# A change to a kernel

A Trainium2 kernel in Tile for eight cores. Each change is traced through the code before it is run; then its result is given, and at the end why.

## The inputs

From the reference program:

~~~python
D_MODEL = 2048
BATCH = 1
SEQ = 256
DEPTH = 1
PLE_DIM = 256
SC_WIDTH = D_MODEL // 2
SC_KERNEL = 3
CF_WIDTH = D_MODEL // 2
CF_KERNEL = 31
GLA_HEADS = 4
GLA_KEY_DIM = D_MODEL // 2
GLA_VAL_DIM = D_MODEL
GLA_DK = GLA_KEY_DIM // GLA_HEADS
GLA_DV = GLA_VAL_DIM // GLA_HEADS
GLA_GATE_RANK = 16
GLA_GATE_NORMALIZER = 16.0
GLA_CHUNK = 64
D_FF = -(-8 * D_MODEL // (3 * 256)) * 256
EPS = 1e-6
IN_SPLITS = (SC_WIDTH, SC_WIDTH, SC_WIDTH,
             CF_WIDTH, CF_WIDTH,
             GLA_KEY_DIM, GLA_KEY_DIM, GLA_VAL_DIM,
             GLA_VAL_DIM, GLA_GATE_RANK,
             D_MODEL, D_MODEL, D_MODEL)
IN_COLS = sum(IN_SPLITS)
kernel_name = "hybrid_conv_conformer_gla_trunk"
_drawn_inputs = setup_float32
def setup_float32(seed: int = 0) -> dict:
    key = jax.random.key(0)
    ks = jax.random.split(key, 24)
    nrm = lambda k, shape, scale: jax.random.normal(k, shape, jnp.float32) * scale
    gain = lambda k, shape: 1.0 + 0.05 * jax.random.normal(k, shape, jnp.float32)
    L = DEPTH
    return {
        "x": nrm(ks[0], (BATCH, SEQ, D_MODEL), 1.0),
        "p": nrm(ks[1], (DEPTH, BATCH, SEQ, PLE_DIM), 1.0),
        "g_mix": gain(ks[2], (L, D_MODEL)),
        "w_in": nrm(ks[3], (L, D_MODEL, IN_COLS), D_MODEL ** -0.5),
        "sc_conv_w": nrm(ks[4], (L, SC_KERNEL, SC_WIDTH), SC_KERNEL ** -0.5),
        "sc_conv_b": nrm(ks[5], (L, SC_WIDTH), 0.01),
        "w_sc_out": nrm(ks[6], (L, SC_WIDTH, D_MODEL), SC_WIDTH ** -0.5),
        "cf_conv_w": nrm(ks[7], (L, CF_KERNEL, CF_WIDTH), CF_KERNEL ** -0.5),
        "cf_conv_b": nrm(ks[8], (L, CF_WIDTH), 0.01),
        "cf_ln_g": gain(ks[9], (L, CF_WIDTH)),
        "cf_ln_b": nrm(ks[10], (L, CF_WIDTH), 0.01),
        "w_cf_out": nrm(ks[11], (L, CF_WIDTH, D_MODEL), CF_WIDTH ** -0.5),
        "w_gla_gk": nrm(ks[12], (L, GLA_GATE_RANK, GLA_KEY_DIM), GLA_GATE_RANK ** -0.5),
        "b_gla_gk": nrm(ks[13], (L, GLA_KEY_DIM), 0.01),
        "g_gla_norm": gain(ks[14], (L, GLA_DV)),
        "w_gla_out": nrm(ks[15], (L, GLA_VAL_DIM, D_MODEL), GLA_VAL_DIM ** -0.5),
        "w_o": nrm(ks[16], (L, D_MODEL, D_MODEL), D_MODEL ** -0.5),
        "g_ffn": gain(ks[17], (L, D_MODEL)),
        "w_gate_up": nrm(ks[18], (L, D_MODEL, 2 * D_FF), D_MODEL ** -0.5),
        "w_down": nrm(ks[19], (L, D_FF, D_MODEL), D_FF ** -0.5),
        "g_ple": gain(ks[20], (L, D_MODEL)),
        "w_ple_gate": nrm(ks[21], (L, D_MODEL, D_MODEL), D_MODEL ** -0.5),
        "w_ple": nrm(ks[22], (L, PLE_DIM, D_MODEL), PLE_DIM ** -0.5),
        "g_final": gain(ks[23], (D_MODEL,)),
    }
def setup_float32(seed=0):
    import zlib
    import numpy as np
    out = dict(_drawn_inputs(seed))
    spreads = {}
    factors = {'sc_conv_b': 21.535,
     'cf_conv_b': 8.0,
     'cf_ln_g': 3.468,
     'cf_ln_b': 33.236,
     'b_gla_gk': 8.0,
     'g_gla_norm': 4.379,
     'g_ple': 30.682,
     'g_ffn': 3.052}
    for name, (base, spread) in spreads.items():
        noise = np.random.default_rng([zlib.crc32(name.encode()), seed]).standard_normal(out[name].shape)
        drawn = base * np.exp(spread * noise) if base else spread * noise
        out[name] = __import__('jax').numpy.asarray(drawn.astype(out[name].dtype))
    for name, factor in factors.items():
        out[name] = (out[name] * factor).astype(out[name].dtype)
    return out
def setup_inputs():
    return {k: jnp.asarray(v).astype(jnp.bfloat16) for k, v in setup_float32(0).items()}
~~~

## The kernel

This version passes the check below. Lines that stand in the diff are not repeated here, as marked.

~~~python
import numpy as np
import concourse.bass as bass
from concourse import mybir
G8 = [list(range(8))]
BF = mybir.dt.bfloat16
F32 = mybir.dt.float32
ACT = mybir.ActivationFunctionType
ALU = mybir.AluOpType
AX = mybir.AxisListType
CORES = ("core_a", "core_b", "hbm")
PAIRS = ("core_a", "core_b")
D = 2048
T = 256
P = 128
KT = D // P
EPS = 1e-6
O_SCB, O_SCC, O_SCX, O_CFA, O_CFG = 0, 1024, 2048, 3072, 4096
O_Q, O_K, O_V, O_G, O_LR = 5120, 6144, 7168, 9216, 11264
O_MA, O_MB, O_MC = 11280, 13328, 15376
SUB = 32
NB = T // SUB
def input_shard_spec():
    return {
        "g_ffn": (None, CORES),
        "g_ple": (None, CORES),
        "g_final": (CORES,),
        "sc_conv_w": (None, None, CORES),
        "sc_conv_b": (None, CORES),
        "cf_conv_w": (None, None, CORES),
        "cf_conv_b": (None, CORES),
        "cf_ln_g": (None, CORES),
        "cf_ln_b": (None, CORES),
        "w_gla_gk": (None, None, PAIRS),
        "b_gla_gk": (None, PAIRS),
        "g_gla_norm": (None, "hbm"),
        "w_sc_out": (None, None, CORES),
        "w_cf_out": (None, None, CORES),
        "w_gla_out": (None, None, CORES),
        "w_o": (None, None, CORES),
        "w_down": (None, None, CORES),
        "w_ple_gate": (None, None, CORES),
        "w_ple": (None, None, CORES),
    }
ET = mybir.EngineType
ORDER = {ET.PE, ET.DVE, ET.Activation}
def kernel(tc, ins, outs):
    nc = tc.nc
    out = outs[0]
    V, S, PE, GP = nc.vector, nc.scalar, nc.tensor, nc.gpsimd
    pid = nc.partition_id()
    head = pid // 2
    w_in = ins["w_in"]
    from contextlib import ExitStack
    with ExitStack() as st:
        cst = st.enter_context(tc.sbuf_pool(name="cst", bufs=1))
        wp = st.enter_context(tc.sbuf_pool(name="wp", bufs=1))
        ap_ = st.enter_context(tc.sbuf_pool(name="act", bufs=1))
        ps = st.enter_context(tc.psum_pool(name="ps", bufs=4))
        pt = st.enter_context(tc.psum_pool(name="pt", bufs=2))
        est = ExitStack()
        ep = est.enter_context(tc.sbuf_pool(name="early", bufs=1))
        tpool = [est.enter_context(tc.sbuf_pool(name="tmpe", bufs=8))]
        nbuf = [2]
        class _TP:
            def tile(self, shape, dt, name, bufs=None):
                n_ = int(np.prod(shape[1:])) * (4 if dt == F32 else 2)
                if bufs == 1:
                    return ep.tile(shape, dt, name=name)
                tag, nb = ("f16", 8) if n_ <= 16 else ("f512", nbuf[0]) if n_ <= 512 else ("f1k", nbuf[0])
                return tpool[0].tile(shape, dt, name=name, tag=tag, bufs=nb)
        tp = _TP()
        def win_slice(off, width, k0=0, k1=KT):
            return w_in[0, k0 * P:k1 * P, bass.ds(off, width)].rearrange("(k p) c -> p k c", p=P)
        def wload(dst, src):
            nc.sync.dma_start(out=dst, in_=src)
        ident_np = np.eye(P, dtype=np.float32)
        tri_np = np.triu(np.ones((P, P), np.float32))
        itab = nc.inline_tensor(ident_np.astype(mybir.dt.np(BF)), name="itab")
        ctab = nc.inline_tensor(np.concatenate([ident_np, tri_np, np.ones((P, P), np.float32)], axis=1), name="ctab")
        identb = cst.tile([P, P], BF, name="identb")
        rows1 = cst.tile([KT, P], BF, name="rows1")
        wgk = cst.tile([17, 256], BF, name="wgk")
# ... lines 83 to 92 stand in the diff
        tri32 = cf32[:, P:2 * P]
        mask0 = cf32[:, P:3 * P]
        ones32 = cf32[:, 2 * P:3 * P]
        onesb = cst.tile([P, P], BF, name="onesb")
        V.memset(onesb[:], 1.0)
        mhalf = cst.tile([P, 4], F32, name="mhalf")
        V.memset(mhalf[:], -0.5)
        NBK = 4
# ... lines 101 to 109 stand in the diff
                       ("ln_g", ins["cf_ln_g"][:, :]), ("ln_b", ins["cf_ln_b"][:, :]),
                       ("gn", ins["g_gla_norm"][0, :].rearrange("(a b) -> a b", b=P)),
                       ("g_ffn", ins["g_ffn"][0, :].rearrange("(a b) -> a b", b=P)),
# ... lines 113 to 122 stand in the diff
        def part(t, off, k, w):
            return t[:, off:off + k * w].rearrange("p (k c) -> p k c", c=w)
        bg0, bg1, bg2, bg3 = big("bg0"), big("bg1"), big("bg2"), big("bg3")
        wlr = cst.tile([P, KT, 16], BF, name="wlr")
        wk, wq, wv = part(bg0, 0, KT, 256), part(bg0, 4096, KT, 256), part(bg0, 8192, KT, 256)
        wcg, wca, wscc, wscx, wscb = [part(bg1, 2048 * i, KT, 128) for i in range(5)]
        wgo, wma, wmb = part(bg2, 0, KT, 256), part(bg2, 4096, KT, 256), part(bg2, 8192, KT, 256)
        wmc, woc, wgla = part(bg3, 0, KT, 256), part(bg3, 4096, KT, 256), part(bg3, 8192, KT, 256)
        wm = [wma, wmb, wmc]
        wload(wlr[:], win_slice(O_LR, 16))
        def load_win(dst, off):
            for k0 in (0, 8):
                wload(dst[:, k0:k0 + 8, :], win_slice(off, dst.shape[2], k0, k0 + 8))
        load_win(wk, head * 256 + O_K)
        load_win(wq, head * 256 + O_Q)
        load_win(wv, pid * 256 + O_V)
        load_win(wcg, pid * 128 + O_CFG)
        load_win(wca, pid * 128 + O_CFA)
        load_win(wscc, pid * 128 + O_SCC)
        load_win(wscx, pid * 128 + O_SCX)
        load_win(wscb, pid * 128 + O_SCB)
        load_win(wgo, pid * 256 + O_G)
        for i, o in enumerate((O_MA, O_MB, O_MC)):
            load_win(wm[i], pid * 256 + o)
        x_own = ep.tile([P, 2, 256], BF, name="x_own")
# ... lines 148 to 157 stand in the diff
        wload(woc[:, 0:8, :], ins["w_sc_out"][0].rearrange("(k p) c -> p k c", p=P))
        wload(woc[:, 8:16, :], ins["w_cf_out"][0].rearrange("(k p) c -> p k c", p=P))
        load_k16(wgla, ins["w_gla_out"])
        bg4 = big("bg4")
        wo, wpg, = part(bg4, 0, KT, 256), part(bg4, 4096, KT, 256)
        load_k16(wo, ins["w_o"])
        def vc(nm, i=0):
            return vec[:, R_[nm] + i:R_[nm] + i + 1]
        def rsqrt(dst, ss, n_, scale):
            t = tp.tile([P, 4], F32, name="rs_t")
            V.tensor_scalar(t[:, :n_], ss, scale, EPS, ALU.mult, ALU.add)
# ... lines 169 to 179 stand in the diff
                dg = tp.tile([P, P], F32, name="dg")
                V.tensor_scalar(dg[:], ident32, c, None, ALU.mult)
                bp = pt.tile([P, P], F32, name="bp", tag="t")
                PE.matmul(bp[:], lhsT=ones32, rhs=dg[:], start=True, stop=True)
                S.copy(dst[:, i * P:(i + 1) * P], bp[:])
        def allgather(dst, src, pat, stream):
            with tc.collective(replica_groups=G8, shared_outs=[dst], sems=1, stream=stream) as cc:
                inc = cc.remote_dma_broadcast_einops(dst, src, remote_sem=cc.sems[0], repeat=pat)
# ... lines 188 to 227 stand in the diff
        def colmm2(w):
            z = ps.tile([P, 2, T], F32, name="zp", tag="m")
            for t_ in range(2):
                colmm(z[:, t_, :], w, t_ * P)
            return z
        lrT = cst.tile([17, T], BF, name="lrT")
        V.memset(lrT[:], 1.0)
        lp = ps.tile([16, T], F32, name="lp", tag="m")
        for k in range(KT):
            PE.matmul(lp[:], lhsT=wlr[:, k, :], rhs=hT[:, k, :], start=(k == 0), stop=(k == KT - 1))
        S.copy(lrT[0:16, :], lp[:])
        kz = ep.tile([P, 2, T], BF, name="kz")
        kps = ps.tile([P, 2, T], F32, name="kps", tag="m")
        colmm(kps[:, 0, :], wk, 0)
        gp = pt.tile([P, 2, T], F32, name="gp", tag="t")
        for t_ in range(2):
            PE.matmul(gp[:, t_, :], lhsT=wgk[:, t_ * P:(t_ + 1) * P], rhs=lrT[:], start=True, stop=True)
        F2 = [P, 2, T]
        ab = ep.tile(F2, F32, name="ab")
        mn = ep.tile(F2, F32, name="mn")
        V.tensor_scalar(mn[:], gp[:], 0.0, None, ALU.min)
        V.scalar_tensor_tensor(ab[:], mn[:], 2.0, gp[:], ALU.mult, ALU.subtract)
        S.activation(ab[:], ab[:], ACT.Exp)
        S.activation(ab[:], ab[:], ACT.Ln, bias=1.0)
        V.tensor_tensor(mn[:], mn[:], ab[:], ALU.subtract)
        zer = ep.tile([P, T], F32, name="zer")
        GP.memset(zer[:], 0.0)
        bcum = ep.tile(F2, F32, name="bcum")
        for t_ in range(2):
            V.tensor_tensor_scan(bcum[:, t_, :], mn[:, t_, :], zer[:], 0.0, ALU.add, ALU.add)
        b4 = bcum[:].rearrange("p t (b s) -> p (t b) s", s=SB)
        ctr = b4[:, :, SB // 2 - 1:SB // 2]
        dd = ep.tile([P, 2 * NBK, SB], F32, name="dd")
        V.tensor_tensor(dd[:], b4, ctr.to_broadcast([P, 2 * NBK, SB]), ALU.subtract)
        V.tensor_scalar(dd[:], dd[:], 960.0, -960.0, ALU.min, ALU.max)
        bc16 = cst.tile([P, 2 * NBK], F32, name="bc16")
        V.tensor_scalar(bc16[:], ctr.rearrange("p a o -> p (a o)"), 1.0 / 16, None, ALU.mult)
        en = ep.tile([P, 2, NBK, SB], BF, name="en")
        S.activation(en[:].rearrange("p t b s -> p (t b s)"), dd[:].rearrange("p b s -> p (b s)"), ACT.Exp, scale=-1.0 / 16)
        eq = ep.tile(F2, BF, name="eq")
        S.activation(eq[:].rearrange("p t s -> p (t s)"), dd[:].rearrange("p b s -> p (b s)"), ACT.Exp, scale=1.0 / 16)
        colmm(kps[:, 1, :], wk, P)
        S.copy(kz[:], kps[:])
        v_ps = pt.tile([P, 64], BF, name="v_ps", tag="t")
        PE.transpose(v_ps[:, :NR], rows[:NR, :], identb[:NR, :NR])
        vec = cst.tile([P, 64], F32, name="vec")
        V.tensor_copy(vec[:, :NR], v_ps[:, :NR])
        for c0 in range(0, CK, 4):
            c1 = min(CK, c0 + 4)
            GP.tensor_tensor(dgw[:, c0:c1, :], identb[:].unsqueeze(1).to_broadcast([P, c1 - c0, P]),
                             vec[:, R_["cf_w"] + c0:R_["cf_w"] + c1].unsqueeze(2).to_broadcast([P, c1 - c0, P]), ALU.mult)
        qps = colmm2(wq)
        Qp = ep.tile(F2, BF, name="Qp")
        V.scalar_tensor_tensor(Qp[:], qps[:], 0.0625, eq[:], ALU.mult, ALU.mult)
        Kd = Kp[:, :, 0:NBK * (T + SB)].rearrange("p t (b j) -> p t b j", j=T + SB)
        V.tensor_tensor(Kd[:, :, :, 0:SB], kz[:].rearrange("p t (b s) -> p t b s", s=SB), en[:], ALU.mult)
        eb = ep.tile([P, 2, NBK, T], BF, name="eb")
        for B in range(1, NBK):
            w_ = B * SB
            for t_ in range(2):
                S.activation(eb[:, t_, B, :w_], bcum[:, t_, :w_], ACT.Exp, scale=-1.0 / 16,
                             bias=bc16[:, t_ * NBK + B:t_ * NBK + B + 1])
            V.tensor_tensor(Kp[:, :, B * T:B * T + w_], kz[:, :, :w_], eb[:, :, B, :w_], ALU.mult)
        vb = ep.tile([P, 2, 256], BF, name="vb")
        vp = ps.tile([P, 2, 256], F32, name="vp", tag="m")
        for h in range(2):
            for k in range(KT):
                PE.matmul(vp[:, h, :], lhsT=hT[:, k, h * P:(h + 1) * P], rhs=wv[:, k, :], start=(k == 0), stop=(k == KT - 1))
        S.copy(vb[:], vp[:])
        P0 = ep.tile([P, T], BF, name="P0")
        P1 = ep.tile([P, P], BF, name="P1")
        s0 = pt.tile([P, T], F32, name="s0", tag="s0", bufs=1)
        s1 = pt.tile([P, P], F32, name="s1", tag="s1", bufs=1)
        for B in range(NBK):
            for t_ in range(2):
                PE.matmul(s0[:, B * SB:(B + 1) * SB], lhsT=Kp[:, t_, B * T:B * T + P],
                          rhs=Qp[:, t_, B * SB:(B + 1) * SB], start=(t_ == 0), stop=(t_ == 1))
        HB = NBK // 2
        for B in range(HB, NBK):
            for t_ in range(2):
                PE.matmul(s1[:, (B - HB) * SB:(B - HB + 1) * SB], lhsT=Kp[:, t_, B * T + P:B * T + 2 * P],
                          rhs=Qp[:, t_, B * SB:(B + 1) * SB], start=(t_ == 0), stop=(t_ == 1))
        V.scalar_tensor_tensor(P0[:], s0[:], 1e30, mask0, ALU.min, ALU.mult)
        V.scalar_tensor_tensor(P1[:], s1[:], 1e30, tri32, ALU.min, ALU.mult)
        cps = ps.tile(F2, F32, name="cps", tag="m")
        colmm(cps[:, 0, :], wcg, 0)
        csig = zer
        S.activation(csig[:], cps[:, 0, :], ACT.Tanh, scale=0.5)
        V.tensor_scalar(csig[:], csig[:], 0.5, 0.5, ALU.mult, ALU.add)
        u_pad = ep.tile([P, CK - 1 + T], BF, name="u_pad")
        V.memset(u_pad[:, 0:CK - 1], 0.0)
        oT = mn
        st6 = cst.tile([P, 6], F32, name="st6")
        sqo = ep.tile(F2, BF, name="sqo")
        op_ = ps.tile(F2, F32, name="op_", tag="m")
        for e in range(2):
            PE.matmul(op_[:, e, :], lhsT=vb[:, 0, e * P:(e + 1) * P], rhs=P0[:], start=True, stop=False)
            PE.matmul(op_[:, e, P:T], lhsT=vb[:, 1, e * P:(e + 1) * P], rhs=P1[:], start=False, stop=True)
        V.tensor_copy(oT[:], op_[:])
        S.activation(sqo[:].rearrange("p e t -> p (e t)"), op_[:].rearrange("p e t -> p (e t)"), ACT.Square)
        colmm(cps[:, 1, :], wca, 0)
        V.tensor_tensor(u_pad[:, CK - 1:], cps[:, 1, :], csig[:], ALU.mult)
        sp = pt.tile([P, 6], F32, name="sp", tag="t")
        for h in range(2):
            for e in range(2):
                PE.matmul(sp[:, 4 + h:5 + h], lhsT=sqo[:, e, h * P:(h + 1) * P], rhs=onesb[:, 0:1], start=(e == 0), stop=(e == 1))
        scps = ps.tile(F2, F32, name="scps", tag="m")
        colmm(scps[:, 0, :], wscc, 0)
        scc = tp.tile([P, T], F32, name="scc", bufs=1)
        S.copy(scc[:], scps[:, 0, :])
        cv = ps.tile([P, T], F32, name="cv", tag="m")
        for j in range(CK):
            PE.matmul(cv[:], lhsT=dgw[:, j, :], rhs=u_pad[:, j:j + T], start=(j == 0), stop=(j == CK - 1))
        cacc = ep.tile([P, T], F32, name="cacc")
        cb = ep.tile(F2, BF, name="cb")
        V.tensor_scalar(cb[:, 0, :], cv[:], vc("cf_b"), None, ALU.add)
        S.activation(cb[:, 1, :], cv[:], ACT.Square, bias=vc("cf_b"))
        V.tensor_scalar(cacc[:], cv[:], vc("cf_b"), None, ALU.add)
        colmm(scps[:, 1, :], wscx, 0)
        s_pad = ep.tile([P, 2 + T], F32, name="s_pad")
        V.memset(s_pad[:, 0:2], 0.0)
        V.tensor_tensor(s_pad[:, 2:], scc[:], scps[:, 1, :], ALU.mult)
        sacc = tp.tile([P, T], F32, name="sacc", bufs=1)
        for h in range(2):
            for q_ in range(2):
                PE.matmul(sp[:, q_ * 2 + h:q_ * 2 + h + 1], lhsT=cb[:, q_, h * P:(h + 1) * P], rhs=onesb[:, 0:1], start=True, stop=True)
        V.tensor_copy(st6[:], sp[:])
        stg = ap_.tile([P, 8, 6], F32, name="stg")
        allgather(stg[:], st6[:], "R p f -> S p R f", "st")
        V.tensor_scalar(sacc[:], s_pad[:, 0:T], vc("sc_w", 0), vc("sc_b"), ALU.mult, ALU.add)
        for j in range(1, 3):
            V.scalar_tensor_tensor(sacc[:], s_pad[:, j:j + T], vc("sc_w", j), sacc[:], ALU.mult, ALU.add)
        bps = ps.tile([P, T], F32, name="bps", tag="m")
        colmm(bps[:], wscb, 0)
        HV = [(0, P), (P, T)]
        msg1 = [ap_.tile([P, 4, P], BF, name=f"msg1_{h}") for h in range(2)]
        for h, (a, b) in enumerate(HV):
            V.tensor_tensor(msg1[h][:, 0, :], sacc[:, a:b], bps[:, a:b], ALU.mult)
        gz = colmm2(wgo)
        th = ab
        S.activation(th[:].rearrange("p e t -> p (e t)"), gz[:].rearrange("p e t -> p (e t)"), ACT.Tanh, scale=0.5)
        V.tensor_scalar(th[:], th[:], 0.5, 0.5, ALU.mult, ALU.add)
        for e in range(2):
# ... lines 371 to 382 stand in the diff
        mu = mr[:, 0:2]
        V.tensor_scalar(mu, cs4[:, 0:2], 1.0 / 1024, None, ALU.mult)
        mu2 = cst.tile([P, 2], F32, name="mu2")
        V.tensor_tensor(mu2[:], mu, mu, ALU.mult)
        var = cst.tile([P, 4], F32, name="var")
        V.scalar_tensor_tensor(var[:, 0:2], cs4[:, 2:4], 1.0 / 1024, mu2[:], ALU.mult, ALU.subtract)
        go2 = cst.tile([P, 2], F32, name="go2")
        V.tensor_reduce(go2[:], stg[:, bass.ds(head * 2, 2), 4:6].rearrange("p r f -> p f r"), AX.X, ALU.add)
        V.tensor_scalar(var[:, 2:4], go2[:], 1.0 / 512, None, ALU.mult)
        rsqrt(mr[:, 2:6], var[:], 4, 1.0)
        B1 = bcast_ps(mr[:, 0:4], "B1")
        B2 = bcast_ps(mr[:, 4:6], "B2")
        for h, (a, b) in enumerate(HV):
            V.tensor_tensor(cacc[:, a:b], cacc[:, a:b], B1[:, a:b], ALU.subtract)
            V.tensor_tensor(cacc[:, a:b], cacc[:, a:b], B1[:, T + a:T + b], ALU.mult)
            V.tensor_scalar(cacc[:, a:b], cacc[:, a:b], vc("ln_g"), vc("ln_b"), ALU.mult, ALU.add)
            ct = tp.tile([P, P], F32, name="ct")
            S.activation(ct[:], cacc[:, a:b], ACT.Tanh, scale=0.5)
# ... lines 401 to 406 stand in the diff
                ev = xe[:, 0:4096].rearrange("p (r s t) -> p r s t", r=8, s=4)
            else:
                ev = xe[:, 4096:8192].rearrange("p (r s t) -> p r s t", r=8, s=4)
            allgather(ev.rearrange("p r s t -> p r (s t)"), msg1[h][:].rearrange("p s t -> p (s t)"),
                      "R p f -> S p R f", f"a{h}")
            y1.append(ev)
        mgate(1)
        xoT = cst.tile([P, 2, T], F32, name="xoT")
        pT = ep.tile([P, 2, T], BF, name="pT")
        for (dst, src) in ((xoT, x_own), (pT, p_sb)):
            for c in range(2):
                xp = pt.tile([P, T], BF, name="xp", tag="t")
# ... lines 419 to 435 stand in the diff
        pid704 = pid * 704
        for k0 in range(0, KT, 4):
# ... lines 438 to 446 stand in the diff
        for b in range(5):
            wload(wdn[:, b * 8:b * 8 + 8, :], wdv[b * P:(b + 1) * P, :, :])
        wload(wdn[0:64, 40:48, :], wdv[640:704, :, :])
        load_k16(wpg, ins["w_ple_gate"])
# ... lines 451 to 457 stand in the diff
                for i in range(3):
                    up = ps.tile([P, P], F32, name="up", tag="m")
                    if i < 2:
                        for r in range(8):
                            PE.matmul(up[:], lhsT=woc[:, i * 8 + r, cs], rhs=ev[:, r, i, :], start=(r == 0), stop=(r == 7))
                    else:
                        for r in range(8):
                            for e in range(2):
                                PE.matmul(up[:], lhsT=wgla[:, r * 2 + e, cs], rhs=ev[:, r, 2 + e, :],
                                          start=(r == 0 and e == 0), stop=(r == 7 and e == 1))
                    ups.append(up)
                t1 = tp.tile([P, P], F32, name="t1")
                t2 = tp.tile([P, P], F32, name="t2")
                V.tensor_tensor(t1[:], ups[0][:], sm[:, 0, c, a:b], ALU.mult)
                V.tensor_tensor(t2[:], ups[1][:], sm[:, 1, c, a:b], ALU.mult)
                V.tensor_tensor(t1[:], t1[:], t2[:], ALU.add)
# ... lines 474 to 497 stand in the diff
            r = tp.tile([P, 1], F32, name="rr")
# ... lines 499 to 521 stand in the diff
                    PE.matmul(fp[:], lhsT=w[:, k, cs], rhs=evb[:, k // 2, (k % 2) * P:(k % 2 + 1) * P],
                              start=(k == 0), stop=(k == KT - 1))
                return fp
            msg4 = lp_.tile([P, 6, P], BF, name=f"msg4_{h}")
            V.memset(msg4[64:128, 5, :], 0.0)
# ... lines 527 to 532 stand in the diff
                    fg = ffmm(wrem, slice(0, P))
                    gsrc, usrc, np_ = fg[0:64, :], fg[64:128, :], 64
                g_ = tp.tile([P, P], F32, name="g_")
                V.tensor_tensor(g_[:np_, :], gsrc, R1[:np_, :], ALU.mult)
                s_ = tp.tile([P, P], F32, name="s_")
                S.activation(s_[:np_, :], g_[:np_, :], ACT.Silu)
                u_ = tp.tile([P, P], F32, name="u_")
                if i < 5:
                    V.tensor_tensor(u_[:], usrc, R1[:], ALU.mult)
                else:
# ... lines 543 to 556 stand in the diff
                for b_ in range(5):
# ... lines 558 to 599 stand in the diff
~~~

## The check

Each version is built for the chip and then run in the instruction-level simulator with its race detector on. The run must end, and the outputs must be finite and agree with the reference within bounds. A version can fail by a data race, a semaphore race, a deadlock, NaN or inf, wrong values, a read of memory that it has not written, or a refusal by the build. The simulator fills memory that was never written with NaN and refuses most reads of bytes that still belong to an earlier tile. Tile gives a tile its slot at its first write; tiles of one tag take their slots in the order in which the code first writes them, while other ready work may be reordered; a deadlock over slots is found when the kernel is built. The race detector takes semaphore waits and drains, with what follows from them, as order. Queue order serves between TensorE's matmuls and transposes, except in the row-tile case below; on another engine it does not order a compute instruction's write after an earlier compute instruction's read, whatever the distance. It also counts as data races, when nothing orders them, two engines on one PSUM bank and 32-partition quadrant, reads included; two matmuls from different row tiles of one tiling mode into one bank and quadrant; and two Pool instructions in which different Q7 cores both read or both write the same 16 partitions, the cores being counted from each operand's start partition. A wait on an engine's compute instruction covers its earlier compute instructions. Most reads of SBUF or PSUM bytes last written under another tensor's name are refused, padding included.

## Change 1, to the kernel above

~~~diff
--- before.py
+++ after.py
@@ -83,10 +83,12 @@
         cf32 = cst.tile([P, 3 * P], F32, name="cf32")
         xe = ap_.tile([P, 4 * D], BF, name="xe")
         x_sb = xe[:, 0:2 * D].rearrange("p (h d) -> p h d", h=2)
-        for h in range(2):
-            nc.sync.dma_start(out=x_sb[:, h, :], in_=ins["x"][0, h * P:(h + 1) * P, :])
         nc.scalar.dma_start(out=identb[:], in_=itab[:])
         nc.scalar.dma_start(out=rows1[:], in_=ins["g_mix"][0, :].rearrange("(a b) -> a b", b=P))
+        for h in range(2):
+            for q_ in range(2):
+                nc.sync.dma_start(out=x_sb[:, h, q_ * 1024:(q_ + 1) * 1024],
+                                  in_=ins["x"][0, h * P:(h + 1) * P, q_ * 1024:(q_ + 1) * 1024])
         nc.scalar.dma_start(out=wgk[0:16, :], in_=ins["w_gla_gk"][0])
         nc.scalar.dma_start(out=wgk[16:17, :], in_=ins["b_gla_gk"][:, :])
         ident32 = cf32[:, 0:P]
@@ -101,9 +103,9 @@
         SB = T // NBK
         KW = NBK * T
         Kp = ep.tile([P, 2, KW + T], BF, name="Kp")
-        GP.memset(Kp[:], 0.0)
         rows = cst.tile([64, P], BF, name="rows")
         R_ = {}
+        rlist = []
         n = 0
         for nm, ap in (("cf_w", ins["cf_conv_w"][0]), ("sc_w", ins["sc_conv_w"][0]), ("sc_b", ins["sc_conv_b"][:, :]),
                        ("cf_b", ins["cf_conv_b"][:, :]),
@@ -113,10 +115,9 @@
                        ("g_ple", ins["g_ple"][0, :].rearrange("(a b) -> a b", b=P))):
             m = ap.shape[0]
             R_[nm] = n
-            nc.gpsimd.dma_start(out=rows[n:n + m, :], in_=ap)
+            rlist.append((n, m, ap))
             n += m
         NR = n
-        nc.gpsimd.dma_start(out=cf32[:], in_=ctab[:])
         BIG = 12288
         def big(nm):
             return wp.tile([P, BIG], BF, name=nm, tag="big", bufs=5)
@@ -148,10 +149,6 @@
         p_sb = ep.tile([P, 2, 256], BF, name="p_sb")
         gfin = cst.tile([P, 256], BF, name="gfin")
         w_ple = cst.tile([P, 2, 256], BF, name="w_ple")
-        nc.gpsimd.dma_start(out=x_own[:], in_=ins["x"][0, :, bass.ds(pid * 256, 256)].rearrange("(h p) c -> p h c", p=P))
-        nc.gpsimd.dma_start(out=p_sb[:], in_=ins["p"][0, 0].rearrange("(h p) c -> p h c", p=P))
-        nc.gpsimd.dma_start(out=gfin[:], in_=ins["g_final"][:].unsqueeze(0).to_broadcast([P, 256]))
-        nc.gpsimd.dma_start(out=w_ple[:], in_=ins["w_ple"][0].rearrange("(k p) c -> p k c", p=P))
         def load_k16(t, src):
             for k0 in (0, 8):
                 wload(t[:, k0:k0 + 8, :], src[0, k0 * P:(k0 + 8) * P, :].rearrange("(k p) c -> p k c", p=P))
@@ -169,11 +166,15 @@
             GP.tensor_tensor(dst, t[:, :n_], mhalf[:, :n_], ALU.pow)
         def bcast_ps(cols, nm):
             n_ = cols.shape[1]
-            dg = dd[:].rearrange("p b s -> p (b s)").rearrange("p (n c) -> p n c", c=P)[:, 0:n_, :]
-            V.tensor_tensor(dg, ident32.unsqueeze(1).to_broadcast([P, n_, P]),
-                            cols.unsqueeze(2).to_broadcast([P, n_, P]), ALU.mult)
+            hl = tp.tile([P, 2, 4], BF, name="hl")
+            V.tensor_copy(hl[:, 0, 0:n_], cols)
+            V.tensor_tensor(hl[:, 1, 0:n_], cols, hl[:, 0, 0:n_], ALU.subtract)
+            dg = dd[:].rearrange("p b s -> p (b s)").bitcast(BF).rearrange("p (i n c) -> p i n c", i=2, c=P)[:, :, 0:n_, :]
             bp = pt.tile([P, n_ * P], F32, name=nm, tag="t")
-            PE.matmul(bp[:], lhsT=ones32, rhs=dg.rearrange("p n c -> p (n c)"), start=True, stop=True)
+            for i in range(2):
+                V.tensor_tensor(dg[:, i], identb[:].unsqueeze(1).to_broadcast([P, n_, P]),
+                                hl[:, i, 0:n_].unsqueeze(2).to_broadcast([P, n_, P]), ALU.mult)
+                PE.matmul(bp[:], lhsT=onesb[:], rhs=dg[:, i].rearrange("p n c -> p (n c)"), start=(i == 0), stop=(i == 1))
             return bp
         def bcast_rows(dst, cols):
             for i, c in enumerate(cols):
@@ -188,40 +189,55 @@
                 cc.wait_inc(cc.sems[0], inc, acquire=[dst])
         ms_ctx = tc.manual_schedule(engines=ORDER)
         ms_ctx.__enter__()
-        gm_ps = pt.tile([P, KT], BF, name="gm_ps", tag="t")
-        PE.transpose(gm_ps[:], rows1[:], identb[:KT, :KT])
+        wps = pt.tile([P, P], F32, name="wps", tag="s0", bufs=1)
+        for _ in range(56):
+            PE.matmul(wps[:], lhsT=onesb[:], rhs=onesb[:], start=True, stop=True)
         gmix = cst.tile([P, KT], F32, name="gmix")
-        S.copy(gmix[:], gm_ps[:])
         hT = ep.tile([P, KT, T], BF, name="hT")
         ss = cst.tile([P, 2, 2], F32, name="ss")
         r0 = cst.tile([P, 2], F32, name="r0")
         dgr = ep.tile([P, 2, P], BF, name="dgr")
         CK = 31
-        dgw = ep.tile([P, CK, P], BF, name="dgw")
-        sqj = dgw[:].rearrange("p k c -> p (k c)")
-        CS = 1152
+        gbuf = ap_.tile([P, 2, 2112], BF, name="gbuf")
+        gflat = gbuf[:].rearrange("p a b -> p (a b)")
+        dgw = gflat[:, 0:CK * P].rearrange("p (k c) -> p k c", c=P)
         rst_ = tp.tile([P, 2], F32, name="rst_", bufs=1)
         rsm = tp.tile([P, 2], F32, name="rsm", bufs=1)
-        for h in range(2):
-            V.scalar_tensor_tensor(sqj[:, CS:D], x_sb[:, h, CS:], 1.0, x_sb[:, h, CS:], ALU.mult, ALU.mult,
-                                   accum_out=ss[:, h, 1:2])
-            S.activation(sqj[:, :CS], x_sb[:, h, :CS], ACT.Square, accum_out=ss[:, h, 0:1])
+        HD = D // 2
+        gm_ps = pt.tile([P, KT], BF, name="gm_ps", tag="t")
+        PE.transpose(gm_ps[:], rows1[:], identb[:KT, :KT])
+        for h in range(2):
+            V.scalar_tensor_tensor(gflat[:, 0:HD], x_sb[:, h, 0:HD], 1.0, x_sb[:, h, 0:HD], ALU.mult, ALU.mult,
+                                   accum_out=ss[:, h, 0:1])
+            S.activation(gflat[:, HD:D], x_sb[:, h, HD:D], ACT.Square, accum_out=ss[:, h, 1:2])
+            if h == 0:
+                V.tensor_copy(gmix[:], gm_ps[:])
             V.tensor_tensor(rsm[:, h:h + 1], ss[:, h, 0:1], ss[:, h, 1:2], ALU.add)
             V.tensor_scalar(rst_[:, h:h + 1], rsm[:, h:h + 1], 1.0 / D, EPS, ALU.mult, ALU.add)
-            GP.tensor_tensor(r0[:, h:h + 1], rst_[:, h:h + 1], mhalf[:, 0:1], ALU.pow)
+            pw_i = GP.tensor_tensor(r0[:, h:h + 1], rst_[:, h:h + 1], mhalf[:, 0:1], ALU.pow)
             V.tensor_scalar(dgr[:, h, :], identb[:], r0[:, h:h + 1], None, ALU.mult)
+        for h in range(2):
             for k0 in range(0, KT, 4):
                 tr = ps.tile([P, 4, P], F32, name="tr", tag="m")
                 for j in range(4):
                     PE.matmul(tr[:, j, :], lhsT=x_sb[:, h, (k0 + j) * P:(k0 + j + 1) * P], rhs=dgr[:, h, :],
                               start=True, stop=True)
-                if k0 % 8 == 0:
+                if k0 % 8 == 0 or (h == 1 and k0 == 12):
                     V.tensor_tensor(hT[:, k0:k0 + 4, h * P:(h + 1) * P], tr[:],
                                     gmix[:, k0:k0 + 4].unsqueeze(2).to_broadcast([P, 4, P]), ALU.mult)
                 else:
                     for j in range(4):
                         S.activation(hT[:, k0 + j, h * P:(h + 1) * P], tr[:, j, :], ACT.Copy,
                                      scale=gmix[:, k0 + j:k0 + j + 1])
+        with tc.issue_after(getattr(pw_i, "ins", pw_i)):
+            GP.memset(Kp[:], 0.0)
+            for (n0, m0, ap0) in rlist:
+                nc.gpsimd.dma_start(out=rows[n0:n0 + m0, :], in_=ap0)
+            nc.gpsimd.dma_start(out=cf32[:], in_=ctab[:])
+            nc.gpsimd.dma_start(out=x_own[:], in_=ins["x"][0, :, bass.ds(pid * 256, 256)].rearrange("(h p) c -> p h c", p=P))
+            nc.gpsimd.dma_start(out=p_sb[:], in_=ins["p"][0, 0].rearrange("(h p) c -> p h c", p=P))
+            nc.gpsimd.dma_start(out=gfin[:], in_=ins["g_final"][:].unsqueeze(0).to_broadcast([P, 256]))
+            nc.gpsimd.dma_start(out=w_ple[:], in_=ins["w_ple"][0].rearrange("(k p) c -> p k c", p=P))
         def colmm(dst, w, c0):
             for k in range(KT):
                 PE.matmul(dst, lhsT=w[:, k, c0:c0 + P], rhs=hT[:, k, :], start=(k == 0), stop=(k == KT - 1))
@@ -371,12 +387,13 @@
             V.scalar_tensor_tensor(th[:, e, :], gz[:, e, :], vc("gn", e), th[:, e, :], ALU.mult, ALU.mult)
         V.tensor_tensor(oT[:], oT[:], th[:], ALU.mult)
         sm = ap_.tile([P, 3, 2, T], BF, name="sm")
-        def mgate(i):
-            mz = colmm2(wm[i])
+        def mgate(i, mz=None, cols=slice(0, T)):
+            if mz is None:
+                mz = colmm2(wm[i])
             mt = tp.tile(F2, BF, name="mt")
             S.activation(mt[:].rearrange("p e t -> p (e t)"), mz[:].rearrange("p e t -> p (e t)"), ACT.Tanh, scale=0.5)
             V.tensor_scalar(sm[:, i, :, :], mt[:], 0.5, 0.5, ALU.mult, ALU.add)
-        mgate(0)
+        mz0 = colmm2(wm[0])
         cs4 = cst.tile([P, 4], F32, name="cs4")
         V.tensor_reduce(cs4[:], stg[:, :, 0:4].rearrange("p r f -> p f r"), AX.X, ALU.add)
         mr = cst.tile([P, 6], F32, name="mr")
@@ -401,6 +418,7 @@
             V.tensor_tensor(msg1[h][:, 2:4, :], oT[:, :, a:b], B2[:, a:b].unsqueeze(1).to_broadcast([P, 2, P]), ALU.mult)
             V.tensor_scalar(ct[:], ct[:], 0.5, 0.5, ALU.mult, ALU.add)
             V.tensor_tensor(msg1[h][:, 1, :], cacc[:, a:b], ct[:], ALU.mult)
+        mgate(0, mz0)
         y1 = []
         for h in range(2):
             if h == 0:
@@ -419,17 +437,22 @@
                 for h in range(2):
                     PE.transpose(xp[:, h * P:(h + 1) * P], src[:, h, c * P:(c + 1) * P], identb[:])
                 S.copy(dst[:, c, :], xp[:])
-        mgate(2)
+        def mhalf_gate(h):
+            a, b = HV[h]
+            mz = ps.tile([P, 2, P], F32, name="mzh", tag="m")
+            for c in range(2):
+                for k in range(KT):
+                    PE.matmul(mz[:, c, :], lhsT=wmc[:, k, c * P:(c + 1) * P], rhs=hT[:, k, a:b], start=(k == 0), stop=(k == KT - 1))
+            mt = tp.tile([P, 2, P], BF, name="mth")
+            S.activation(mt[:], mz[:], ACT.Tanh, scale=0.5)
+            V.tensor_scalar(sm[:, 2, :, a:b], mt[:], 0.5, 0.5, ALU.mult, ALU.add)
+        mhalf_gate(0)
         pw = ap_.tile([P, 2, 256], F32, name="pw")
         for h in range(2):
             pp = pt.tile([P, 256], F32, name="pp", tag="t")
             for c in range(2):
                 PE.matmul(pp[:], lhsT=pT[:, c, h * P:(h + 1) * P], rhs=w_ple[:, c, :], start=(c == 0), stop=(c == 1))
             S.copy(pw[:, h, :], pp[:])
-        est.close()
-        lp_ = st.enter_context(tc.sbuf_pool(name="late", bufs=1, reuse_waits="tile"))
-        nbuf[0] = 8
-        tpool[0] = st.enter_context(tc.sbuf_pool(name="tmpl", bufs=8, reuse_waits="tile"))
         w_gu = ins["w_gate_up"]
         bgg, bgu = big("bgg"), big("bgu")
         wgu = [part(bgg, 0, KT, 704), part(bgu, 0, KT, 704)]
@@ -438,9 +461,6 @@
             for i in range(2):
                 wload(wgu[i][:, k0:k0 + 4, :],
                       w_gu[0, k0 * P:(k0 + 4) * P, bass.ds(pid704 + i * 5632, 704)].rearrange("(k p) c -> p k c", p=P))
-        wrem = lp_.tile([P, KT, P], BF, name="wrem")
-        for i in range(2):
-            GP.tensor_copy(wrem[:, :, i * 64:(i + 1) * 64], wgu[i][:, :, 640:704])
         bgd = big("bgd")
         wdn = part(bgd, 0, 48, 256)
         wdv = ins["w_down"][0].rearrange("(r f) c -> f r c", f=704)
@@ -451,7 +471,7 @@
         g2 = []
         for h, (a, b) in enumerate(HV):
             ev = y1[h]
-            msg2 = lp_.tile([P, 2, P], BF, name=f"msg2_{h}")
+            msg2 = ap_.tile([P, 2, P], BF, name=f"msg2_{h}")
             for c in range(2):
                 cs = slice(c * P, (c + 1) * P)
                 ups = []
@@ -474,24 +494,37 @@
                 t3 = tp.tile([P, P], F32, name="t3")
                 V.tensor_tensor(t3[:], ups[2][:], sm[:, 2, c, a:b], ALU.mult)
                 V.tensor_tensor(msg2[:, c, :], t1[:], t3[:], ALU.add)
-            ev2f = lp_.tile([P, 8, 129], F32, name=f"ev2_{h}", tag="g4", bufs=4)
-            ev2 = ev2f[:].rearrange("p r f -> p (r f)").bitcast(BF)[:, 0:2048].rearrange("p (r f) -> p r f", r=8)
+            ev2 = gbuf[:, h, 0:2048].rearrange("p (r f) -> p r f", r=8)
             allgather(ev2, msg2[:].rearrange("p s t -> p (s t)"), "R p f -> S p R f", f"b{h}")
             g2.append(ev2)
+            if h == 0:
+                mhalf_gate(1)
+        est.close()
+        lp_ = st.enter_context(tc.sbuf_pool(name="late", bufs=1, reuse_waits="tile"))
+        nbuf[0] = 8
+        tpool[0] = st.enter_context(tc.sbuf_pool(name="tmpl", bufs=8, reuse_waits="tile"))
         x1 = lp_.tile([P, 2, T], F32, name="x1")
-        def send_x(xv, a, b, gname, h, stream):
-            msgf = lp_.tile([P, 129], F32, name=f"msg{stream}_{h}")
-            msg = msgf[:].bitcast(BF)
-            sq = tp.tile([P, 2, P], BF, name="sq")
-            sp = pt.tile([P, 1], F32, name="sp", tag="t")
-            for c in range(2):
-                V.tensor_scalar(msg[:, c * P:(c + 1) * P], xv[:, c, a:b], vc(gname, c), None, ALU.mult)
-                S.activation(sq[:, c, :], xv[:, c, a:b], ACT.Square)
-                PE.matmul(sp[:], lhsT=sq[:, c, :], rhs=onesb[:, 0:1], start=(c == 0), stop=(c == 1))
-            V.tensor_copy(msgf[:, 128:129], sp[:])
-            ev = lp_.tile([P, 8, 129], F32, name=f"ev{stream}_{h}", tag="g4", bufs=4)
-            allgather(ev[:], msgf[:], "R p f -> S p R f", f"{stream}{h}")
-            return ev
+        class Send:
+            def __init__(self, xv, gname, h, stream):
+                self.xv, self.gname, self.h, self.stream = xv, gname, h, stream
+                self.msgf = lp_.tile([P, 129], F32, name=f"msg{stream}_{h}")
+                self.msg = self.msgf[:].bitcast(BF)
+                self.sq = lp_.tile([P, 2, P], BF, name=f"sq{stream}_{h}")
+            def put(self, c):
+                a, b = HV[self.h]
+                S.activation(self.sq[:, c, :], self.xv[:, c, a:b], ACT.Square)
+                V.tensor_scalar(self.msg[:, c * P:(c + 1) * P], self.xv[:, c, a:b], vc(self.gname, c), None, ALU.mult)
+            def go(self, dst):
+                sp = pt.tile([P, 1], F32, name="sp", tag="t")
+                for c in range(2):
+                    PE.matmul(sp[:], lhsT=self.sq[:, c, :], rhs=onesb[:, 0:1], start=(c == 0), stop=(c == 1))
+                V.tensor_copy(self.msgf[:, 128:129], sp[:])
+                allgather(dst, self.msgf[:], "R p f -> S p R f", f"{self.stream}{self.h}")
+                return dst
+        def g4buf(nm):
+            return lp_.tile([P, 8, 129], F32, name=nm, tag="g4", bufs=2)[:]
+        def gslot(i):
+            return gbuf[:, i, 0:2064].bitcast(F32).rearrange("p (r f) -> p r f", r=8)
         def recv_r(ev):
             s8 = tp.tile([P, 1], F32, name="s8")
             V.tensor_reduce(s8[:], ev[:, :, 128], AX.X, ALU.add)
@@ -499,23 +532,38 @@
             rsqrt(r[:], s8[:], 1, 1.0 / D)
             return r
         def bview(ev):
-            return ev[:].rearrange("p r f -> p (r f)").bitcast(BF).rearrange("p (r f) -> p r f", r=8)
+            return ev.rearrange("p r f -> p (r f)").bitcast(BF).rearrange("p (r f) -> p r f", r=8)
         g3 = []
+        prev = None
         for h, (a, b) in enumerate(HV):
+            snd = Send(x1, "g_ffn", h, "c")
             for c in range(2):
                 xp_ = ps.tile([P, P], F32, name="xp_", tag="m")
                 for k in range(KT):
                     PE.matmul(xp_[:], lhsT=wo[:, k, c * P:(c + 1) * P], rhs=g2[h][:, k // 2, (k % 2) * P:(k % 2 + 1) * P],
                               start=(k == 0), stop=(k == KT - 1))
                 V.tensor_tensor(x1[:, c, a:b], xp_[:], xoT[:, c, a:b], ALU.add)
-            g3.append(send_x(x1, a, b, "g_ffn", h, "c"))
+                snd.put(c)
+                if prev is not None and c == 0:
+                    g3.append(prev.go(g4buf("ev3_0")))
+            prev = snd
+        g3.append(prev.go(g4buf("ev3_1")))
         g4 = []
+        wrem = lp_.tile([P, KT, P], BF, name="wrem")
+        R1s = [lp_.tile([P, P], F32, name=f"R1_{h}") for h in range(2)]
+        def ffn_r(h):
+            r1 = recv_r(g3[h])
+            dg = tp.tile([P, P], F32, name="dg")
+            V.tensor_scalar(dg[:], ident32, r1[:], None, ALU.mult)
+            return dg
+        def ffn_b(h, dg):
+            bp = pt.tile([P, P], F32, name="bp", tag="t")
+            PE.matmul(bp[:], lhsT=ones32, rhs=dg[:], start=True, stop=True)
+            S.copy(R1s[h][:], bp[:])
+        dgs = {0: ffn_r(0)}
         for h, (a, b) in enumerate(HV):
-            ev = g3[h]
-            r1 = recv_r(ev)
-            evb = bview(ev)
-            R1 = tp.tile([P, P], F32, name="R1"  )
-            bcast_rows(R1, [r1[:, 0:1]])
+            evb = bview(g3[h])
+            R1 = R1s[h]
             def ffmm(w, cs):
                 fp = ps.tile([P, P], F32, name="fp", tag="m")
                 for k in range(KT):
@@ -527,6 +575,8 @@
             for i in range(6):
                 if i < 5:
                     fg = ffmm(wgu[0], slice(i * P, (i + 1) * P))
+                    if i == 0 and h == 0:
+                        ffn_b(0, dgs[0])
                     fu = ffmm(wgu[1], slice(i * P, (i + 1) * P))
                     gsrc, usrc, np_ = fg[:], fu[:], P
                 else:
@@ -543,14 +593,28 @@
                     S.copy(u_[0:64, :], usrc)
                     V.tensor_tensor(u_[0:64, :], u_[0:64, :], R1[0:64, :], ALU.mult)
                 V.tensor_tensor(msg4[:np_, i, :], s_[:np_, :], u_[:np_, :], ALU.mult)
+                if h == 0 and i == 1:
+                    dgs[1] = ffn_r(1)
+                if h == 0 and i == 2:
+                    ffn_b(1, dgs[1])
+                    S.copy(wrem[:, :, 0:64], wgu[0][:, :, 640:704])
+                    V.tensor_copy(wrem[:, :, 64:128], wgu[1][:, :, 640:704])
             ev4 = (xe[:, 0:6144] if h == 0 else lp_.tile([P, 6144], BF, name="ev4_1")[:]).rearrange("p (r s t) -> p r s t", r=8, s=6)
             allgather(ev4.rearrange("p r s t -> p r (s t)"), msg4[:].rearrange("p s t -> p (s t)"),
                       "R p f -> S p R f", f"d{h}")
             g4.append(ev4)
         x2 = lp_.tile([P, 2, T], F32, name="x2")
+        x2s = [lp_.tile([P, 256], F32, name=f"x2s_{h}") for h in range(2)]
+        def x2tr(h):
+            x2t = ps.tile([P, 256], F32, name="x2t", tag="m")
+            for c in range(2):
+                PE.transpose(x2t[:, c * P:(c + 1) * P], x2[:, c, HV[h][0]:HV[h][1]], ident32)
+            S.copy(x2s[h][:], x2t[:])
         g5 = []
+        prev = None
         for h, (a, b) in enumerate(HV):
             ev4 = g4[h]
+            snd = Send(x2, "g_ple", h, "e")
             for c in range(2):
                 cs = slice(c * P, (c + 1) * P)
                 dp_ = ps.tile([P, P], F32, name="dp_", tag="m")
@@ -558,42 +622,58 @@
                     for r in range(8):
                         PE.matmul(dp_[:], lhsT=wdn[:, b_ * 8 + r, cs], rhs=ev4[:, r, b_, :],
                                   start=(b_ == 0 and r == 0), stop=False)
+                    if b_ == 1 and c == 0 and prev is not None:
+                        g5.append(prev.go(gslot(0)))
+                        x2tr(0)
                 for r in range(8):
                     PE.matmul(dp_[:], lhsT=wdn[0:64, 40 + r, cs], rhs=ev4[0:64, r, 5, :], start=False, stop=(r == 7))
                 V.tensor_tensor(x2[:, c, a:b], dp_[:], x1[:, c, a:b], ALU.add)
-            g5.append(send_x(x2, a, b, "g_ple", h, "e"))
-        for h, (a, b) in enumerate(HV):
-            ev = g5[h]
-            r2 = recv_r(ev)
-            rh = tp.tile([P, 1], F32, name="rh")
-            V.tensor_scalar(rh[:], r2[:], 0.5, None, ALU.mult)
-            x2t = ps.tile([P, 256], F32, name="x2t", tag="m")
-            for c in range(2):
-                PE.transpose(x2t[:, c * P:(c + 1) * P], x2[:, c, a:b], ident32)
-            x2s = tp.tile([P, 256], F32, name="x2s")
-            S.copy(x2s[:], x2t[:])
+                snd.put(c)
+            prev = snd
+        def plemm(h):
             gp_ = ps.tile([P, 256], F32, name="gp_", tag="m")
             for k in range(KT):
-                PE.matmul(gp_[:], lhsT=bview(ev)[:, k // 2, (k % 2) * P:(k % 2 + 1) * P], rhs=wpg[:, k, :],
+                PE.matmul(gp_[:], lhsT=bview(g5[h])[:, k // 2, (k % 2) * P:(k % 2 + 1) * P], rhs=wpg[:, k, :],
                           start=(k == 0), stop=(k == KT - 1))
+                if h == 0 and k == 10:
+                    g5.append(prev.go(gslot(1)))
+                    x2tr(1)
+            return gp_
+        def ple_fin(h, gp_, rh):
+            a, b = HV[h]
             th = tp.tile([P, 256], F32, name="thp")
             S.activation(th[:], gp_[:], ACT.Tanh, scale=rh[:])
             V.tensor_scalar(th[:], th[:], 0.5, 0.5, ALU.mult, ALU.add)
             V.tensor_tensor(th[:], th[:], pw[:, h, :], ALU.mult)
             x3 = tp.tile([P, 256], F32, name="x3")
-            V.tensor_tensor(x3[:], th[:], x2s[:], ALU.add)
+            V.tensor_tensor(x3[:], th[:], x2s[h][:], ALU.add)
             msg6f = lp_.tile([P, 129], F32, name=f"msg6_{h}")
             msg6 = msg6f[:].bitcast(BF)
             V.tensor_tensor(msg6[:, 0:256], x3[:], gfin[:], ALU.mult)
             sqx = tp.tile([P, 256], BF, name="sqx")
-            s3 = tp.tile([P, 1], F32, name="s3")
-            S.activation(sqx[:], x3[:], ACT.Square, accum_out=s3[:])
-            V.tensor_copy(msg6f[:, 128:129], s3[:])
-            ev6 = lp_.tile([P, 8, 129], F32, name=f"ev6_{h}", tag="g4", bufs=4)
-            allgather(ev6[:], msg6f[:], "R p f -> S p R f", f"f{h}")
+            S.activation(sqx[:], x3[:], ACT.Square, accum_out=msg6f[:, 128:129])
+            ev6 = g4buf(f"ev6_{h}")
+            allgather(ev6, msg6f[:], "R p f -> S p R f", f"f{h}")
+            return ev6
+        def rhalf(h):
+            r2 = recv_r(g5[h])
+            rh = tp.tile([P, 1], F32, name="rh")
+            V.tensor_scalar(rh[:], r2[:], 0.5, None, ALU.mult)
+            return rh
+        def finish(h, ev6):
+            a, b = HV[h]
             r3 = recv_r(ev6)
             ob = xe[:, 6144 * (1 - h):6144 * (1 - h) + 2048].rearrange("p (r f) -> p r f", r=8)
-            V.tensor_scalar(ob[:, 0:5, :], bview(ev6)[:, 0:5, 0:256], r3[:], None, ALU.mult)
-            S.activation(ob[:, 5:8, :], bview(ev6)[:, 5:8, 0:256], ACT.Copy, scale=r3[:])
-            nc.sync.dma_start(out=out[0, a:b, :], in_=ob.rearrange("p r f -> p (r f)"))
+            V.tensor_scalar(ob[:, 0:4, :], bview(ev6)[:, 0:4, 0:256], r3[:], None, ALU.mult)
+            S.activation(ob[:, 4:8, :], bview(ev6)[:, 4:8, 0:256], ACT.Copy, scale=r3[:])
+            nc.sync.dma_start(out=out[0, a:b, 0:1024], in_=ob[:, 0:4, :].rearrange("p r f -> p (r f)"))
+            nc.scalar.dma_start(out=out[0, a:b, 1024:2048], in_=ob[:, 4:8, :].rearrange("p r f -> p (r f)"))
+        rh0 = rhalf(0)
+        gp0 = plemm(0)
+        f0 = ple_fin(0, gp0, rh0)
+        rh1 = rhalf(1)
+        gp1 = plemm(1)
+        f1 = ple_fin(1, gp1, rh1)
+        finish(0, f0)
+        finish(1, f1)
         ms_ctx.__exit__(None, None, None)
~~~

### Trace

1. Hunks in order.
   - The `x` load becomes four DMAs.
   - The `Kp` memset and the gpsimd loads move into `issue_after`.
   - `bcast_ps` becomes a two-term BF16 split through `hl` and `dd`.
   - 56 warm-up matmuls write `wps` (tag `s0`), and `gmix` is copied on V.
   - `dgw` and the square scratch move to `gbuf` in pool `act`.
   - The `dgr` and transpose loops are split.
   - `mgate(0)` is split, and `mgate(2)` becomes two `mhalf_gate` calls.
   - `est.close()` moves after the mix stage, and `msg2` moves to `act`.
   - `ev2` moves to `gbuf`, and a `Send` class is added.
   - Tag `g4` has two slots instead of four; `gslot` reuses `gbuf`.
   - `R1s`, `x2s` and late `wrem` copies are added; the tail is reordered and the output store split.

2. Moved loads: does any reader come before them? `cf32` is first read through `mask0`, `tri32` and `ident32` after the hT loop. `rows` is first read by the `v_ps` transpose, and `Kp` is first written over by `Kd`. `x_own`, `p_sb`, `gfin` and `w_ple` are read later still. The new `bcast_ps` reads `identb` and `onesb`, both written earlier. Each writer still precedes its first reader.

3. Warm-up: `wps` is [128,128] F32 in tag `s0`, one slot. PSUM holds m 4, t 2, s0 1, s1 1, which is 8 banks. `wps` is never read, and `s0` takes its slot later, written by TensorE with `start=True` per group. It closes there.

4. `bcast_ps`: `dd` holds 2·4·64 = 512 F32, which is 1024 BF16 = 2·4·128. At n_=4 each term is 512 columns, one bank; `start=(i == 0)` and `stop=(i == 1)` form one group. For B2, n_=2 uses 256 columns. The high plus low BF16 terms keep about 16 bits, enough for a BF16 message.

5. `gbuf`: rows are 2112 BF16. `dgw` takes flat 0:3968 of 4224. `ev2` takes 0:2048 of row h, and `gslot` takes 0:2064, or 1032 F32 = 8·129. Can a peer's b0 land while this core's convolution reads `dgw`? A peer sends b0 after receiving a0 from every core, and this core's a0 carries `cacc`, which comes from `cv`. e0 follows d0, which follows c0, whose x1 half has read `g2[0]`; the same holds for half 1. All views belong to one tensor.

6. Tag `f512` now serves t1, t2, t3 with two slots, since `nbuf` is still 2. Trip h=0, c=0: t1 and t2 take both. `V.tensor_tensor(t1[:], t1[:], t2[:], ALU.add)` ends t2 before t3 is first written, and slots come from the free ones, so t3 gets t2's. t1 and t3 end at `msg2`. `mth` comes before and after these trips. No wait cycle appears.

7. `prev.go`: for c, half 0 goes out in trip h=1, c=0; half 1 after the loop. `ffn_r(1)` at i=1 waits for c1, already issued. e0 goes out inside h=1, c=0 at b_=1; its `sp` uses a tag `t` bank while `dp_` is open in an m bank. e1 goes out at k=10 of `plemm(0)`, before `rhalf(1)`. No receive precedes its own send.

8. `wrem` is filled at h=0, i=2 and first read at i=5. `R1s[0]` is written after the first `fg` and before the first `g_`. `x2s[0]` and `x2s[1]` are written before `ple_fin`. These reads are covered.

9. Space, early phase, bytes per partition. `wp` is 5·24576 = 122880. `cst`, padded to 32: 256+256+512+1536+256+32+256+512+512+1024+64+32+32+512+32+256+192+2048 = 8320. `act` is `xe` 16384, `stg` 192, `msg1` 2048, `sm` 3072, `pw` 2048, `gbuf` 8448, `msg2` 1024, giving 33216. These add to 164416. The early tiles come to about 42.9 thousand and `tmpe` to 256+1024+2048 = 3328, so about 210650. The Trainium skill's SBUF page gives about 208 KiB, 212992 bytes, as usable after the descriptor scratch. The early phase fits.

10. Space, late phase. `late` holds:
   - `x1` 2048;
   - six messages of 516, padded to 544: 3264;
   - four `sq` of 512: 2048;
   - `g4` 2·4128 = 8256;
   - `wrem` 4096;
   - `R1s` 1024;
   - `msg4` 3072;
   - `ev4_1` 12288;
   - `x2` 2048;
   - `x2s` 2048.

   The sum is 40192. `nbuf[0] = 8` gives `tmpl` 8·32 + 8·512 + 8·1024 = 12544; `thp` and `x3` do use the 1024-byte tag. The phase needs 164416 + 40192 + 12544 = 217152, which is 4160 over 212992.

11. Does the same count accept the passing code? There `act` is 23744, so the base is 154944. `late` is 2048 + 3264 + 4·4128 + 4096 + 3072 + 12288 + 2048 + 1024 = 44352, plus 12544: 211840. That fits with 1152 left, so the count agrees with it. The change saves 8256 in `g4` and 1024 of late `msg2`, but adds 9472 to `act`, which stays open throughout, and 5120 for `sq`, `R1s` and `x2s`. Net growth is 5312 against 1152 free. `dgw` leaving the early pool gives nothing back, because that space was already reused by the late pools.

12. Could fewer slots be charged? Only four 1024-byte tiles remain late; charging four gives 213056, still 64 over, a margin as thin as the padding. A tag is stated to own `bufs` slots, so 217152 is the figure the lines support.

13. Remaining tail: `ob` for half 0 is `xe` 6144:8192, for half 1 0:2048, both after their former gathers were read. `accum_out` into `msg6f` is F32 column 128, clear of BF16 columns 0:256. Both output stores read what V and S wrote.

14. Orders, names and values close. The fault expected first is at build: the late pools do not fit beside the enlarged `act` pool. The uncertainty lies in the exact byte limit and how slots are charged.

Verdict before the run: the build refuses it (chance of passing: 42 in 100).

### Result

The version was refused by the build.

~~~text
ValueError: Not enough space for pool "tmpl" with 12.25 kb per partition, max_allocated=0 in MemoryType.SB. There was 8.03125 kb per partition left
Pool allocated at kernel.py:576
~~~

## Trying a fix

Steps 10 to 12 found this fault: "tmpl" asks 12.25 kb, 12544 bytes, where 8.03125 kb, 8224 bytes, are left. It is 4320 short. A repair must save that; eight `f1k` slots serve only `thp` and `x3`, so two slots save 6144.

~~~diff
--- before.py
+++ after.py
@@ -67,5 +67,5 @@
                 if bufs == 1:
                     return ep.tile(shape, dt, name=name)
-                tag, nb = ("f16", 8) if n_ <= 16 else ("f512", nbuf[0]) if n_ <= 512 else ("f1k", nbuf[0])
+                tag, nb = ("f16", 8) if n_ <= 16 else ("f512", nbuf[0]) if n_ <= 512 else ("f1k", 2)
                 return tpool[0].tile(shape, dt, name=name, tag=tag, bufs=nb)
         tp = _TP()
~~~

"tmpl" becomes 256 + 4096 + 2048 = 6400 bytes of the 8224 left. The early phase already had two `f1k` slots and does not grow. In the late phase `thp` and `x3` of half 0 end before half 1 writes its own in the fixed engine order, so no slot cycle appears. The remaining risk is a fault that the build error hid, in the reuse of `gbuf` or in the `g4` slots across cores. Chance of passing: 82 in 100.

The patched version passed the check.

The pass confirms that 6400 bytes fit the room left and that two late `f1k` slots close no cycle; the patched version was not run on a chip. The patch cures the fault. It gives up spare slots: tiles of half 1 reuse those of half 0, so they wait for the last uses there. Setting `nbuf[0]` below 8 would also shrink `tmpl`, but would take `f512` slots too.

## Why change 1 failed

The deciding rule is the pool's slot count: a tag owns all its `bufs` slots, used or not, and a pool that stays open adds to every later phase. The rule comes from the way Tile reserves pools. Before the change `dgw` lay in `early` and both `ev2` tiles in `late`, two pools that share space over time. By the same count `tmpl` then fitted with 992 bytes to spare.

On a chip. The build refuses this version, so no program exists and nothing reaches a chip.

The trace in hindsight. The forecast was right. Steps 10 and 11 decided it: the size of `tmpl` and the net growth of 5312 recount.

Step 10 is false in "4160 over 212992": its sums imply 8384 bytes left where the message gives 8224, so its limit or its total is 160 off. Step 11 is false by the same 160 in "1152 left" and "5312 against 1152 free": 992 remained.

Step 12 is false in "still 64 over": four slots make `tmpl` 8448, which is 224 over.

The build's message settles the doubt of step 14 about slot charging: all eight slots are charged. Of the byte limit it gives only the room left. The closures in steps 2 to 8 and 13 fit the patched version, which keeps those lines and passed. No second fault showed.

To carry over. When buffers move from phase-scoped pools into a pool that stays open, or new tiles join a late pool, add up every live pool in padded bytes, with each tag charged its full `bufs` slots even if fewer tiles are ever live.
